# A change to a kernel

A Trainium2 kernel in raw Bass. Each change is traced through the code before it is run; then its result is given, and at the end why.

## The inputs

From the reference program:

~~~python
D_MODEL = 1024
BATCH = 1
SEQ = 512
DEPTH = 1
HEAD_DIM = 64
RWKV_HEADS = 4
RWKV_N = 64
RWKV_W = RWKV_HEADS * RWKV_N
RWKV_DECAY_RANK = 64
RWKV_AAA_RANK = 64
RWKV_GATE_RANK = 128
RWKV_LN_EPS = 64e-5
MLSTM_HEADS = 4
MLSTM_DV = 64
MLSTM_DK = 32
MLSTM_W = MLSTM_HEADS * MLSTM_DV
MLSTM_CONV = 4
MLSTM_CHUNK = 64
GATE_SOFTCAP = 15.0
SWA_Q_HEADS = 4
SWA_KV_HEADS = 2
SWA_WINDOW = 128
SWA_W = SWA_Q_HEADS * HEAD_DIM
SWA_KV_W = SWA_KV_HEADS * HEAD_DIM
FOX_HEADS = 4
FOX_W = FOX_HEADS * HEAD_DIM
ATTN_BLOCK = 128
REL_BUCKETS = 32
REL_MAX_DIST = 128
D_FF = 2816
FFN_CONV = 3
NORM_EPS = 1e-6
RWKV_SPLITS = (RWKV_W, RWKV_W, RWKV_W, RWKV_DECAY_RANK, RWKV_AAA_RANK, RWKV_GATE_RANK)
MLSTM_SPLITS = (2 * MLSTM_HEADS * MLSTM_DK, MLSTM_W, MLSTM_W, MLSTM_HEADS, MLSTM_HEADS)
SWA_SPLITS = (SWA_W, SWA_KV_W, SWA_KV_W)
FOX_SPLITS = (FOX_W, FOX_W, FOX_W, FOX_HEADS)
GROUP_SPLITS = (sum(RWKV_SPLITS), sum(MLSTM_SPLITS), sum(SWA_SPLITS), sum(FOX_SPLITS))
CHUNK = 64
def setup_inputs(seed=0):
    out = dict(first_inputs(seed))
    for name, value in second_inputs(seed + 1).items():
        if name != "x":
            out[name + "_2"] = value
    return out
def setup_inputs(seed=0):
    import zlib
    import numpy as np
    out = dict(_drawn_inputs(seed))
    spreads = {}
    factors = {'rwkv_w_up': 3.314,
     'rwkv_ln_b': 5.078,
     'mlstm_conv_b': 2.866,
     'mlstm_b_i': 8.0,
     'swa_sinks': 8.0,
     'ffn_conv_b': 4.006,
     'ffn1_norm_2': 8.0,
     'mix_norm_2': 3.45,
     'b_a_2': 61.751,
     'gla_out_norm_2': 64.0,
     'ffn2_norm_2': 31.92,
     'final_norm_2': 7.455}
    for name, (base, spread) in spreads.items():
        noise = np.random.default_rng([zlib.crc32(name.encode()), seed]).standard_normal(out[name].shape)
        drawn = base * np.exp(spread * noise) if base else spread * noise
        out[name] = jnp.asarray(drawn.astype(out[name].dtype))
    for name, factor in factors.items():
        out[name] = (out[name] * factor).astype(out[name].dtype)
    return out
~~~

## The kernel

This version passes the check below. Parts that the changes do not touch are left out, as marked.

~~~python
import math
from contextlib import ExitStack
import numpy as np
import concourse.bass as bass
from concourse import mybir
F = mybir.dt.float32
R = mybir.dt.float32r
ALU = mybir.AluOpType
ACT = mybir.ActivationFunctionType
AX = mybir.AxisListType
MUL, ADD, SUB, MAX, MIN = ALU.mult, ALU.add, ALU.subtract, ALU.max, ALU.min
T = 512
NEG = -1.0e30
class Queue:
    def __init__(self, nc, ctx, name):
        self.name = name
        self.sem = ctx.enter_context(nc.semaphore("s_" + name))
        self.items, self.n, self.passed = [], 0, {}
    def wait(self, *points):
        for d in points:
            if isinstance(d, list):
                self.wait(*d)
            elif d is not None and self.passed.get(id(d[0]), 0) < d[1]:
                self.passed[id(d[0])] = d[1]
                self.items.append((None, d[0], d[1]))
    def do(self, fn, *points):
        self.n += 1
        self.put(fn, self.sem, 1, *points)
        return (self.sem, self.n)
    def put(self, fn, sem, by, *points):
        self.wait(*points)
        self.items.append((fn, sem, by))
    def quiet(self, fn, *points):
        self.put(fn, None, 0, *points)
    def dma(self, fn, counter, *points):
        counter.n += 16
        self.put(fn, counter.sem, 16, *points)
        return (counter.sem, counter.n)
    def run(self, eng):
        for fn, sem, by in self.items:
            if fn is None:
                eng.wait_ge(sem, by)
            elif sem is None:
                fn(eng)
            else:
                fn(eng).then_inc(sem, by)
class Counter:
    def __init__(self, nc, ctx, name):
        self.sem, self.n = ctx.enter_context(nc.semaphore("d_" + name)), 0
class Bank:
    def __init__(self, nc, ctx, name):
        self.t = ctx.enter_context(nc.psum_tensor(name, [128, 512], F))
        self.free = None
class Banks:
    def __init__(self, banks):
        self.banks, self.i = banks, 0
    def next(self):
        b = self.banks[self.i % len(self.banks)]
        self.i += 1
        return b
class Prog:
    def __init__(self, nc, ctx):
        self.nc, self.ctx = nc, ctx
        self.pe = Queue(nc, ctx, "pe")
        self.av = Queue(nc, ctx, "act")
        self.dv = Queue(nc, ctx, "dve")
        self.po = Queue(nc, ctx, "pool")
        self.count = 0
    def sb(self, ctx, shape, dt=F):
        self.count += 1
        return ctx.enter_context(self.nc.sbuf_tensor(f"t{self.count}", list(shape), dt))
    def counter(self):
        self.count += 1
        return Counter(self.nc, self.ctx, f"c{self.count}")
    def act(self, out, in_, func, *deps, bias=0.0, scale=1.0, accum=None):
        return self.av.do(lambda e: e.activation(out, in_, func, bias=bias, scale=scale,
                                                 **({} if accum is None else {"accum_out": accum})), *deps)
    def copy(self, out, in_, *deps, q=None):
        if q is None or q is self.av:
            return self.av.do(lambda e: e.activation(out, in_, ACT.Copy), *deps)
        return q.do(lambda e: e.tensor_copy(out, in_), *deps)
    def tt(self, out, a, b, op, *deps, q=None):
        return (q or self.dv).do(lambda e: e.tensor_tensor(out, a, b, op), *deps)
    def ts(self, out, a, s1, s2, op0, op1, *deps, q=None):
        if s2 is None:
            return (q or self.dv).do(lambda e: e.tensor_scalar(out, a, s1, None, op0), *deps)
        return (q or self.dv).do(lambda e: e.tensor_scalar(out, a, s1, s2, op0, op1), *deps)
    def stt(self, out, a, s, b, op0, op1, *deps):
        return self.dv.do(lambda e: e.scalar_tensor_tensor(out=out, in0=a, scalar=s, in1=b, op0=op0, op1=op1), *deps)
    def reduce(self, out, in_, op, *deps):
        return self.dv.do(lambda e: e.tensor_reduce(out, in_, AX.X, op), *deps)
    def recip(self, out, in_, *deps):
        return self.dv.do(lambda e: e.reciprocal(out, in_), *deps)
    def scan(self, out, d0, d1, init, op0, op1, *deps):
        return self.dv.do(lambda e: e.tensor_tensor_scan(out, d0, d1, init, op0, op1), *deps)
    def mset(self, out, v, *deps, q=None):
        return (q or self.po).do(lambda e: e.memset(out, v), *deps)
    def mm(self, out, w, x, start, stop, *deps, last=False):
        fn = lambda e: e.matmul(out, w, x, start=start, stop=stop, skip_group_check=True)
        return self.pe.do(fn, *deps) if last else self.pe.quiet(fn, *deps)
    def tr(self, out, in_, ident, *deps, last=False):
        fn = lambda e: e.transpose(out, in_, ident)
        return self.pe.do(fn, *deps) if last else self.pe.quiet(fn, *deps)
RAW, CUT = 2, 6
class Stream:
    def __init__(self, p, ctx, units):
        sem = lambda n: ctx.enter_context(p.nc.semaphore(n))
        self.p, self.units = p, units
        self.raw = [p.sb(ctx, [128, 1024]) for _ in range(RAW)]
        self.hi = [p.sb(ctx, [128, 512], R) for _ in range(CUT)]
        self.lo = [p.sb(ctx, [128, 512], R) for _ in range(CUT)]
        self.s_load = [sem(f"s_load{n}") for n in range(RAW)]
        self.s_head, self.s_tail, self.s_used = sem("s_head"), sem("s_tail"), sem("s_used")
        self.pieces = [(u, h, min(h + 4, nk) - h) for u, (_, nk) in enumerate(units) for h in range(0, nk, 4)]
        self.cut = self.at = 0
    def loads(self, sp, others):
        cut = np.cumsum([(nk + 3) // 4 for _, nk in self.units])
        for u, (src, nk) in enumerate(self.units):
            if u == 1:
                others(sp)
            if u >= RAW:
                sp.wait_ge(self.s_tail, int(cut[u - RAW]))
            sp.dma_start(self.raw[u % RAW][:, 0:nk * 128], src).then_inc(self.s_load[u % RAW], 16)
        for n in range(min(RAW, len(self.units))):
            sp.wait_ge(self.s_load[n], 16 * len(range(n, len(self.units), RAW)))
    def ahead(self, n):
        for i in range(self.cut, min(self.at + n, len(self.pieces))):
            self.split(i)
            self.cut = i + 1
    def split(self, i):
        u, h, nk = self.pieces[i]
        raw = self.raw[u % RAW][:, h * 128:(h + nk) * 128]
        hi, lo = self.hi[i % CUT][:, 0:nk * 128], self.lo[i % CUT][:, 0:nk * 128]
        self.p.av.put(lambda e: e.activation(hi, raw, ACT.Copy), self.s_head, 1,
                         (self.s_load[u % RAW], 16 * (u // RAW + 1)), (self.s_used, i - CUT + 1))
        self.p.dv.put(lambda e: e.tensor_tensor(lo, raw, hi.bitcast(F), SUB), self.s_tail, 1,
                         (self.s_head, i + 1))
    def product(self, *args):
        g = self.parts(*args)
        while True:
            try:
                next(g)
            except StopIteration as end:
                return end.value
    def pair(self, outs, xh, xl, *free):
        g = self.pair_steps(outs, xh, lambda k: xl[k], *free)
        while True:
            try:
                next(g)
            except StopIteration as end:
                return end.value
    def pair_steps(self, outs, xh, xl, *free):
        pe, at = self.p.pe, self.at
        self.ahead(CUT - 1)
        for k in range(8):
            while xl(k)[1] is None:
                yield
            for u in range(2):
                i = at + 2 * u + k // 4
                hi = self.hi[i % CUT][:, (k % 4) * 128:(k % 4) * 128 + 128]
                lo = self.lo[i % CUT][:, (k % 4) * 128:(k % 4) * 128 + 128]
                ops = [(hi, xh[k]), (hi, xl(k)[0]), (lo, xh[k])]
                signal = 1 if (k == 3 and u == 0) or (k == 7 and u == 0) else 2 if k == 7 else 0
                pe.wait((self.s_tail, i + 1), *free)
                for n, (w, x) in enumerate(ops):
                    fn = lambda e, o=outs[u], w=w, x=x, a=(k == 0 and n == 0), z=(k == 7 and n == 2): e.matmul(
                        o, w, x, start=a, stop=z, skip_group_check=True)
                    if n >= 3 - signal:
                        pe.put(fn, self.s_used, 1, xl(k)[1])
                    else:
                        pe.quiet(fn, xl(k)[1])
            yield
        self.at += 4
        self.ahead(CUT - 1)
        return (self.s_used, at + 2), (self.s_used, at + 4)
    def parts(self, out, units, xh, xl, *free):
        pe = self.p.pe
        total = sum(self.units[self.pieces[self.at][0] + j][1] for j in range(units))
        k = 0
        while k < total:
            self.ahead(CUT - 1)
            i = self.at
            pe.wait((self.s_tail, i + 1), *free)
            nk = self.pieces[i][2]
            for j in range(nk):
                hi = self.hi[i % CUT][:, j * 128:j * 128 + 128]
                lo = self.lo[i % CUT][:, j * 128:j * 128 + 128]
                self.p.mm(out, hi, xh[k], k == 0, False, xl[k][1])
                self.p.mm(out, hi, xl[k][0], False, False)
                if j < nk - 1:
                    self.p.mm(out, lo, xh[k], False, False)
                else:
                    x, stop = xh[k], k == total - 1
                    pe.put(lambda e, lo=lo, x=x, stop=stop: e.matmul(out, lo, x, start=False, stop=stop,
                                                                        skip_group_check=True), self.s_used, 1)
                k += 1
            self.at += 1
            if k < total:
                yield
        return (self.s_used, self.at)
class Begun:
    def __init__(self, rms, extra):
        self.rms, self.extra, self.done, self.third = rms, extra, [], None
    def product(self, W, banks, xh, xl):
        if self.rms:
            two = [banks.next(), banks.next()]
            m = W.pair([b.t[:, :] for b in two], xh, xl, *[b.free for b in two])
            self.done = list(zip(two, m))
            yield
            self.third = W.parts(self.extra.t[:, :], 1, xh, xl, self.extra.free)
            next(self.third)
            self.rms()
            self.rms = None
        if self.done:
            return self.done.pop(0)
        if self.third:
            g, self.third = self.third, None
            m = yield from g
            return self.extra, m
        b = banks.next()
        m = yield from W.parts(b.t[:, :], 1, xh, xl, b.free)
        return b, m
def pipeline(groups):
    groups, live = list(groups), []
    while groups or live:
        if groups:
            live += groups.pop(0)
        for g in list(live):
            try:
                next(g)
            except StopIteration:
                live.remove(g)
        yield
def drive(gens):
    live = list(gens)
    while live:
        for g in list(live):
            try:
                next(g)
            except StopIteration:
                live.remove(g)
VEC = ["norm_mix_pre", "norm_mix_post", "norm_ffn_pre", "norm_ffn_post", "rwkv_mu", "rwkv_w0", "rwkv_a0",
       "rwkv_k_k", "rwkv_k_a", "rwkv_r_k", "rwkv_ln_w", "rwkv_ln_b", "mlstm_conv_w", "mlstm_conv_b",
       "mlstm_norm", "ffn_conv_w", "ffn_conv_b", "ffn1_norm_2", "mix_norm_2", "b_a_2", "gla_out_norm_2",
       "conv_w_2", "ffn2_norm_2", "final_norm_2", "gate_bias", "sinks"]
WID = {"norm_mix_pre": 8, "norm_mix_post": 8, "norm_ffn_pre": 8, "norm_ffn_post": 8, "rwkv_mu": 8,
       "rwkv_w0": 2, "rwkv_a0": 2, "rwkv_k_k": 2, "rwkv_k_a": 2, "rwkv_r_k": 2, "rwkv_ln_w": 2,
       "rwkv_ln_b": 2, "mlstm_conv_w": 8, "mlstm_conv_b": 2, "mlstm_norm": 2, "ffn_conv_w": 66,
       "ffn_conv_b": 22, "ffn1_norm_2": 8, "mix_norm_2": 8, "b_a_2": 2, "gla_out_norm_2": 1,
       "conv_w_2": 12, "ffn2_norm_2": 8, "final_norm_2": 8, "gate_bias": 1, "sinks": 4}
POS, _at = {}, 0
for _n in VEC:
    POS[_n] = _at
    _at += WID[_n]
NVEC = _at
CST = {"ident": 128, "ones": 128, "bones": 128,
       "m64": 64, "reset64": 512,
       "flip": 128, "upS": 128, "upI": 128, "loM": 7 * 128, "upM0": 128, "neg": 128,
       "reset128": 512, "onehot": 384, "negrow": 384}
CPOS, _at = {}, 0
for _n, _w in CST.items():
    CPOS[_n] = _at
    _at += _w
NCST = _at
CA = CPOS["m64"]
CB = CPOS["flip"]
def constants():
    c = np.zeros((128, NCST), np.float32)
    i = np.arange(128)
    p, f = i[:, None], i[None, :]
    def put(name, a, off=0):
        c[0:a.shape[0], CPOS[name] + off:CPOS[name] + off + a.shape[1]] = a
    put("ident", (p == f) * 1.0)
    put("ones", np.ones((128, 128)))
    put("bones", (p // 64 == f // 64) * 1.0)
    put("m64", (p % 64 <= i[None, 0:64]) * 1.0)
    t = np.arange(512)[None, :]
    put("reset64", np.broadcast_to((t % 64 != 0) * 1.0, (128, 512)))
    put("reset128", np.broadcast_to((t % 128 != 0) * 1.0, (128, 512)))
    put("flip", (p + f == 127) * 1.0)
    put("upS", (p < f) * 1.0)
    put("upI", (p <= f) * 1.0)
    for n in range(7):
        s = 1 << n
        off = (p // (2 * s) == f // (2 * s)) & (p % (2 * s) >= s) & (f % (2 * s) < s)
        put("loM", off * 1.0, n * 128)
        if n == 0:
            put("upM0", off.T * 1.0)
    put("neg", np.where(f > p, NEG, 0.0))
    dist = 255 - np.arange(384)
    d = np.clip(dist, 0, 127)
    large = 16 + (np.log(np.maximum(d, 1).astype(np.float32) / 16) / math.log(128 / 16) * 16).astype(np.int32)
    bucket = np.where(d < 16, d, np.minimum(large, 31))
    inside = (dist >= 0) & (dist < 128)
    put("onehot", ((bucket[None, :] == np.arange(32)[:, None]) & inside[None, :]) * 1.0)
    put("negrow", np.broadcast_to(np.where(inside, 0.0, NEG), (4, 384)))
    return c
def mixer1(p, A, bank, W, pk, cA, col, hH, hL, rB, state, rstd_of, tap):
    ident, ones, bones = (cA[:, CPOS[n]:CPOS[n] + 128] for n in ("ident", "ones", "bones"))
    HALF = [slice(0, 64), slice(64, 128)]
    def four(ap, w=128):
        return ap.rearrange("p (q t) -> p q t", q=4)
    def every(ap, two, w):
        return ap.rearrange("p (n two w) -> p n two w", two=2, w=w)[:, :, two, :]
    def over(mask, n=4):
        return mask.unsqueeze(1).broadcast_to([128, n, 128])
    def run(xh, xl, fence, scratch, sq, acc):
        ctx = ExitStack()
        tile = lambda w=T: p.sb(ctx, [128, w])
        tmp = [tile() for _ in range(7)]
        Bn = tile()
# ... lines 312 to 318 left out
        C = {n: cb[:, CPOS[n] - CB:CPOS[n] - CB + CST[n]] for n in ("flip", "upS", "upI", "loM", "upM0", "neg",
# ... lines 320 to 341 left out
        VX = tile(1024)
        PP = tile(1280)
        O = [tile(256) for _ in range(2)]
        TR, UT, hb = tile(), tile(144), tile(1024)
        sm = tile(72)
        Y = {}
# ... lines 348 to 351 left out
            def product():
                b, m = yield from begun.product(W, pb, xh, xl)
                end["pe"] = m
                return b, m
            def plain(dst, *deps):
                b, m = yield from product()
                b.free = end["rB"] = t = p.tt(dst, b.t[:, :], rB[:, :], MUL, m, state["rB"], *deps)
                return t
            def halves(tiles, *deps):
                b, m = yield from product()
                for a in range(2):
                    t = p.stt(tiles[a][HALF[a], :], b.t[HALF[a], :], 0.125, rB[HALF[a], :], MUL, MUL, m,
                              state["rB"], *deps)
                b.free = end["rB"] = t
                return t
            def padded():
                b, m = yield from product()
                s = slot[0] = 1 - slot[0]
                b.free = end["rB"] = t = p.tt(zp[s][:, 3:], b.t[:, :], rB[:, :], MUL, m, state["rB"], zpf[s])
                return s, t
            def shifted(dst, i):
                s, t = yield from padded()
                a = p.act(dst[:, :], zp[s][:, 3:], ACT.Copy, t, scale=par[:, i:i + 1])
                yield
                zpf[s] = t = p.stt(dst[:, :], zp[s][:, 2:T + 2], col("rwkv_mu", i), dst[:, :], MUL, ADD, a)
                return t
# ... lines 378 to 422 left out
        def conv(n):
            while ("conv", n) not in tok:
                yield
            s, t = tok["conv", n]
            dst = mk if n else mq
            w = [col("mlstm_conv_w", 2 * i + n) for i in range(4)]
            a = p.act(dst[:, :], zp[s][:, 3:], ACT.Identity, t, scale=w[3], bias=col("mlstm_conv_b", n))
            yield
            for i in (2, 1, 0):
                a = p.stt(dst[:, :], zp[s][:, i:i + T], w[i], dst[:, :], MUL, ADD, a)
                yield
            tok["mk" if n else "mq"] = p.act(dst[:, :], dst[:, :], ACT.Silu, a)
        ab = Banks([bank[4], bank[5], bank[6], bank[7]])
        P, PT = [sq[0], sq[1]], [acc, PP]
        pfree, tfree = [None, None], [None, None]
        ofree, oset, count = [None, None], [None, None], [0]
        def block(i, h, terms, width, vs, vt, v, dst, sink, *deps):
# ... lines 440 to 443 left out
            m = None
            for t, (w, x, lo, hi) in enumerate(terms):
                m = p.mm(b.t[:, lo:hi], w, x, t == 0, t == len(terms) - 1, b.free, *deps, last=t == len(terms) - 1)
            a = p.reduce(s0, b.t[:, 0:width], MAX, m)
            if sink is None:
# ... lines 449 to 472 left out
        def turn(i, Yp, ys):
            yield
            b = ab.next()
            for c in range(2):
                m = p.tr(b.t[:, 128 * c:128 * c + 128], O[i % 2][:, 128 * c:128 * c + 128], ident, b.free,
                         oset[i % 2], last=c == 1)
            ofree[i % 2] = m
            for c in range(2):
                t = p.copy(Yp[c][:, 128 * i:128 * i + 128], b.t[:, 128 * c:128 * c + 128], m)
            b.free = Y[ys] = Y[ys + 1] = t
        def tokens(src, dst, ready, *deps):
            b = ab.next()
            for n in range(4):
                m = p.tr(b.t[:, 128 * n:128 * n + 128], src[:, 128 * n:128 * n + 128], ident, ready, b.free,
                         last=n == 3)
            b.free = t = dst(m, b)
            return t
        def blocks_of(block_of, Yp, ys):
            groups = []
            for i in range(4):
                for h in (0, 2):
                    groups.append([block_of(i, h), block_of(i, h + 1)])
                    if h == 0 and i:
                        groups[-1].insert(0, turn(i - 1, Yp, ys))
            return pipeline(groups + [[turn(3, Yp, ys)]])
        def attention():
            while not end:
                yield
            for q in (p.pe, p.dv, p.po):
# ... lines 502 to 514 left out
            tfree[1] = t
            while "gates" not in tok:
                yield
            X, G2 = hb[:, 0:T], hb[:, T:2 * T]
# ... lines 519 to 545 left out
            H = hb
            tH = p.av.dma(lambda e: e.dma_start(H[:, :].rearrange("p (h s) -> p h s", h=4),
                                                bass.AP(scratch, 0, [[1, 128], [384, 4], [1, 256]])), l2, t, a)
            yield
            while "sv" not in tok:
                yield
            yield
            SV = VX[:, 0:T]
            vt = tokens(sv, lambda m, b: p.copy(SV, b.t[:, :], m), tok["sv"])
            def swa_block(i, h):
                s0, width = (0, 128) if i == 0 else (128 * (i - 1), 256)
                kv = h // 2
                q = sqz[h % 2][kv][:, 128 * i:128 * i + 128]
                terms = [(q, sk[:, s0:s0 + width], 0, width),
                         (C["flip"], H[:, 256 * h + 256 - width:256 * h + 256], 0, width)]
                return block(i, h, terms, width, range(s0 // 128, i + 1), vt,
                             lambda n: SV[:, 128 * n + 64 * kv:128 * n + 64 * kv + 64],
                             O[i % 2], col("sinks", h), tok["sq", h % 2], tok["sk"], tH)
            yield from blocks_of(swa_block, ysf[0:2], 4)
            used["swa"] = [(q.sem, q.n) for q in (p.pe, p.dv, p.av)]
            while ("fv", 1) not in tok:
                yield
            yield
            FV = VX[:, 0:1024].rearrange("p (n c) -> p n c", n=4)
# ... lines 570 to 572 left out
            def fox_block(i, h):
                j, a = h // 2, h % 2
                width = 128 * (i + 1)
                terms = [(fqz[j][a][:, 128 * i:128 * i + 128], fk[j][:, 0:width], 0, width),
                         (ident[:, 64 + h:65 + h].broadcast_to([128, 128]), TR[:, 0:width], 0, width),
                         (ident, C["neg"], width - 128, width)]
                return block(i, h, terms, width, range(i + 1), vt, lambda n: FV[:, n, 64 * h:64 * h + 64],
                             O[i % 2], None, tok["fq", j], tok["fk", j], tok["TR"])
            yield from blocks_of(fox_block, ysf[2:4], 6)
            used["fox"] = [(q.sem, q.n) for q in (p.pe, p.dv, p.av)]
        def mlstm():
            while "fox" not in used or ("mv", 1) not in tok or "mk" not in tok or "mq" not in tok:
                yield
            free0, mb = used["fox"], ab
# ... lines 587 to 600 left out
            OM = hb[:, :].rearrange("p (n c) -> p n c", n=4)
            free = {"E": [free0, free0], "P": free0, "GB": free0, "so": free0}
            pt, g = [None] * 4, [None]
            def spread(h):
                b = mb.next()
                m = p.mm(b.t[:, :], ident[:, 96 + h:97 + h].broadcast_to([128, 128]), TR[:, :], True, True,
                         b.free, tok["TR"], last=True)
                b.free = g[0] = p.copy(GB[:, :], b.t[:, :], m, free["GB"])
                yield
# ... lines 610 to 647 left out
            for h in range(4):
                groups += [[spread(h)]] + [[keys(h, k)] for k in range(4)]
                groups[-1].append(product(h))
            yield from pipeline(groups)
            ms, pf = free["so"], free["P"]
# ... lines 653 to 660 left out
            state["sq"], state["acc_read"] = [pf, pfree[1]], tfree[0]
            while ("mo", 1) not in tok:
                yield
            for j in range(2):
# ... lines 665 to 671 left out
            def __init__(self, banks, tiles, small):
                self.banks = banks
                self.tmp, self.Bn = tiles[0:7], tiles[7]
                self.KK, self.RZ = tiles[8:10], tiles[10:12]
                self.Vt, self.Kt, self.Bt, self.NT, self.QB, self.QK = tiles[12:18]
                self.RS, self.SA, self.SS = (small[:, 128 * i:128 * i + 128] for i in range(3))
# ... lines 678 to 680 left out
        def rwkv(j, S):
            rb = Banks(S.banks)
            tmp, Bn, KK, RZ, Vt, Kt, Bt = S.tmp, S.Bn, S.KK, S.RZ, S.Vt, S.Kt, S.Bt
            NT, QB, QK, RS, SA, SS = S.NT, S.QB, S.QK, S.RS, S.SA, S.SS
            al = sm[:, 48 + 4 * j:52 + 4 * j]
            if j == 0:
                while ("rkv", 0, 2) not in tok:
                    yield
                for q in (p.pe, p.dv, p.po):
# ... lines 690 to 695 left out
            else:
                while "proj" not in used or "mq" not in tok or "mk" not in tok:
                    yield
                for q in (p.av, p.dv, p.po):
# ... lines 700 to 778 left out
                def masked(lhs, rhs, dst, mask):
                    b = rb.next()
                    for c in range(4):
                        n = slice(256 * g2 + 128 * (c // 2), 256 * g2 + 128 * (c // 2) + 128)
                        m = p.mm(b.t[:, 128 * c:128 * c + 128], lhs(c % 2)[:, n], rhs(c % 2)[:, n], True, True,
                                 b.free, *toks, last=c == 3)
                    b.free = t = p.tt(four(dst[:, :]), four(b.t[:, :]), over(mask), MUL, m, seq, prepped)
                    return t
# ... lines 787 to 881 left out
        def finish(j, g2, S):
            while ("y", j, g2) not in tok:
                yield
            rb, ty, tv2 = tok["y", j, g2]
# ... lines 886 to 909 left out
        def splits():
            while "S1" not in used or "fox" not in used or any(k not in Y for k in (0, 2, 3)):
                yield
            src = [rkv[0][0], rkv[1][0], mo[0], mo[1]] + ysf
            for k, y in enumerate((0, 2, 3, 4, 5, 6, 7)):
                hl[k] = split_tile(p, hH, hL, k, src[y][:, :], Y[y], used["S1"])
            for g2 in range(2):
                while ("half", 1) not in tok or (g2 == 1 and 1 not in Y):
                    yield
                cs = slice(256 * g2, 256 * g2 + 256)
# ... lines 920 to 922 left out
        def first_out():
            while any(hl[k] is None for k in range(7)):
                yield
            xl = lambda k: (hL[k][:, :], hl[k])
            two = [bank[4], bank[5]]
            m = yield from W.pair_steps([b.t[:, :] for b in two], [t[:, :] for t in hH], xl,
                                        *[b.free for b in two])
            p.first_out = list(zip(two, m))
# ... lines 931 to 938 left out
def split_tile(p, hH, hL, k, src, *deps):
    a = p.copy(hH[k][:, :], src, *deps)
    return p.tt(hL[k][:, :], src, hH[k][:, :].bitcast(F), SUB, a)
def mixer2(p, A, bank, W, pk, cA, col, hH, hL, rB, state, rstd_of, tap):
    ident, ones = (cA[:, CPOS[n]:CPOS[n] + 128] for n in ("ident", "ones"))
    def run(xh, xl):
        ctx = ExitStack()
        tile = lambda w=T: p.sb(ctx, [128, w])
        m64 = tile(64)
        reset = tile(T)
# ... lines 949 to 955 left out
        Y = z[9:13] + [tile() for _ in range(4)]
# ... lines 957 to 963 left out
            def one(dst, *deps):
                b, m = yield from begun.product(W, pb, xh, xl)
                b.free = t = p.tt(dst, b.t[:, :], rB[:, :], MUL, m, state["rB"], *deps)
                end["pe"], end["rB"] = m, t
                return t
# ... lines 969 to 997 left out
        B = [tile() for _ in range(2)]
        D = [tile() for _ in range(2)]
        E = [tile() for _ in range(2)]
        QX, QH = ([[tile() for _ in range(2)] for _ in range(2)] for _ in range(2))
        KH = k
        KX = [tile(2048) for _ in range(2)]
        PT = [tile(1024) for _ in range(2)]
        KT = [[tile() for _ in range(2)] for _ in range(2)]
        VT = [tile(), v[0], v[1], v[2]]
        S = KX
        dec = tile(16)
        def clear():
            kz = [p.mset(t[:, :], 0.0, state.get("x_pe")) for t in KX]
            for j in range(2):
                for a in range(2):
                    o = slice(64 - 64 * a, 128 - 64 * a)
                    for t in (QX, QH, KT):
                        zpad = p.mset(t[j][a][o, :], 0.0, state.get("x_pe"), q=p.dv)
                zpad = p.mset(PT[j][:, :], 0.0, state.get("x_pe"), q=p.dv)
            tok.update(kz=kz, zpad=zpad)
        def rates(j):
            while "zpad" not in tok or zt[0] is None:
                yield
            for _ in range(3):
# ... lines 1022 to 1039 left out
        def keys(j):
            while Bt[j] is None or zt[3 + j] is None:
                yield
            kz, zpad = tok["kz"], tok["zpad"]
# ... lines 1044 to 1049 left out
            def decay(n, a0, a1, clamp):
                d = p.tt(D4 if n == 0 else D[j][:, 0:8 * n].rearrange("p (c t) -> p c t", c=8), a0, a1, SUB,
                         Bt[j], dfree[j])
                w = T if n == 0 else 8 * n
                if clamp:
                    d = p.ts(D[j][:, 0:w], D[j][:, 0:w], 1280.0, None, MIN, None, d)
                yield
                e = dfree[j] = p.act(E[j][:, 0:w], D[j][:, 0:w], ACT.Exp, d, efree[j], scale=1.0 / 16)
                yield
                return e
# ... lines 1060 to 1102 left out
        def values():
            for h in range(4):
                while zt[5 + h] is None:
                    yield
                b = gb.next()
                for n in range(4):
                    m = p.tr(b.t[:, 128 * n:128 * n + 128], v[h][:, 128 * n:128 * n + 128], ident, zt[5 + h],
                             b.free, last=n == 3)
                b.free = vtt[h] = p.copy(VT[h][:, :], b.t[:, :], m)
                yield
        def states(j):
            while ktt[j] is None or vtt[2 * j + 1] is None:
                yield
            yield
# ... lines 1117 to 1137 left out
        def head(h):
            j, hh = h // 2, h % 2
            while st[j][7] is None or "silu" not in end:
                yield
            for _ in range(1 + hh):
# ... lines 1143 to 1162 left out
            Yt[h] = p.tt(g[h][:, :], O[:, :], rs[:, :], MUL, t, a)
            while "split" not in end:
                yield
            hl[4 + h] = split_tile(p, hH, hL, 4 + h, g[h][:, :], end["pe"], Yt[h])
# ... lines 1167 to 1173 left out
def build(nc, A, out, stages=(1, 2, 3, 4, 5, 6), taps=None):
    with ExitStack() as ctx:
        p = Prog(nc, ctx)
        bank = [Bank(nc, ctx, f"bank{i}") for i in range(8)]
        def units_of(w, ks):
            n, _, k, _ = w.shape
            res = []
            for c in range(n):
                for k0 in range(0, k, ks):
                    k1 = min(k0 + ks, k)
                    res.append((w[c, :, k0:k1, :].rearrange("p k c -> p (k c)"), k1 - k0))
            return res
        def pairs(a, b):
            return [x for ab in zip(a, b) for x in ab]
# ... lines 1188 to 1195 left out
        units = [u for s in stages for u in order[s]]
        pk = p.sb(ctx, [128, NVEC])
        cA = p.sb(ctx, [128, CA])
        eps = p.sb(ctx, [128, 3])
        p.sb(ctx, [128, (2048 - (nc.sbuf_base + 31) // 32 * 32 % 2048) // 4])
        hH = [p.sb(ctx, [128, T], R) for _ in range(8)]
        hL = [p.sb(ctx, [128, T], R) for _ in range(8)]
        p.h_at = nc.sbuf_base - 16 * 4 * T
        rB = p.sb(ctx, [128, T])
        sq = [p.sb(ctx, [128, T]) for _ in range(2)]
        acc, acc2 = p.sb(ctx, [128, T]), p.sb(ctx, [128, T])
        ident, ones, bones = (cA[:, CPOS[n]:CPOS[n] + 128] for n in ("ident", "ones", "bones"))
        scratch = nc.dram_tensor("bias_rows", (4, 384), F)
        small = p.counter()
        p.av.dma(lambda e: e.dma_start(pk[:, :], A["pk"]), small)
        have = p.av.dma(lambda e: e.dma_start(cA[:, :], A["cst"][:, 0:CA]), small)
        W = Stream(p, ctx, units)
        ldx = [p.counter() for _ in range(8)]
        xctx = ExitStack()
        xt = [p.sb(xctx, [128, T]) for _ in range(8)]
        first = list(xt)
        def load_x(sp):
            for k in range(8):
                sp.dma_start(first[k][:, :], A["xt"][k * 128:(k + 1) * 128, :]).then_inc(ldx[k].sem, 16)
        xtok = [(c.sem, 16) for c in ldx]
        def col(name, i=0, r=slice(0, 128)):
            return pk[r, POS[name] + i:POS[name] + i + 1]
# ... lines 1223 to 1228 left out
        def square_in(k, src, *deps):
            q, sum_, last = (p.dv, acc2, "acc2") if k % 2 else (p.po, acc, "acc")
            if k < 2:
                a = state[last] = p.act(sum_[:, :], src, ACT.Square, state.get("acc_read"), *deps)
                return a
            s = sq[k % 2]
            a = p.act(s[:, :], src, ACT.Square, state["sq"][k % 2], *deps)
            state[last] = state["sq"][k % 2] = p.tt(sum_[:, :], sum_[:, :], s[:, :], ADD, a, state[last], q=q)
            return a
        def rstd_of(psum, mean, eps_, dst, ready, old):
            a = p.act(dst, psum, ACT.Ln, ready, old, scale=mean, bias=eps_)
            return a, p.act(dst, dst, ACT.Exp, a, scale=-0.5)
        def finish_norm(b):
            p.act(eps[:, 2:3], eps[:, 0:1], ACT.Ln)
            p.mm(b.t[:, :], ones, acc[:, :], True, False, state["acc"], b.free)
            m = p.mm(b.t[:, :], ones, acc2[:, :], False, True, state["acc2"], last=True)
            state["acc_read"] = m
            b.free, state["rB"] = rstd_of(b.t[:, :], 1.0 / 1024, eps[:, 0:1], rB[:, :], m, state.get("rB_read"))
        def head(k, gain):
            return p.act(hH[k][:, :], xt[k][:, :], ACT.Copy, xtok[k], state["h"][k], scale=col(gain, k))
        def tail(k, gain, a):
            return p.stt(hL[k][:, :], xt[k][:, :], col(gain, k), hH[k][:, :].bitcast(F), MUL, SUB, a)
        def pre_norm(gain, b):
            for k in range(8):
                if made[k] is None:
                    made[k] = tail(k, gain, head(k, gain))
            W.ahead(CUT)
            for k in range(8):
                if not squared[k]:
                    square_in(k, xt[k][:, :], xtok[k])
            p.rms = lambda: finish_norm(b)
            hl = list(made)
            made[:], squared[:] = [None] * 8, [False] * 8
            return [hH[k][:, :] for k in range(8)], [(hL[k][:, :], hl[k]) for k in range(8)]
        made, squared = [None] * 8, [False] * 8
        def ffn(gain, conv, half, post, then):
            xh, xl = pre_norm(gain, bank[7])
            with ExitStack() as fx:
                fH = [p.sb(fx, [128, T], R) for _ in range(22)]
                fL = [p.sb(fx, [128, T], R) for _ in range(22)]
                fl = []
                tx = ExitStack()
                off = 2 if conv else 0
                ga = [p.sb(tx, [128, off + T]) for _ in range(2)]
                cc = [p.sb(tx, [128, T]) for _ in range(2)]
                uu = [p.sb(tx, [128, T]) for _ in range(2)]
                zero = [p.mset(g[:, 0:off], 0.0, state.get("x_pe")) for g in ga] if conv else [None, None]
                last = [[None] * 3, [None] * 3]
                for f in range(22):
# ... lines 1278 to 1304 left out
                    last[s][1], last[s][2] = tf, tl
                    fl.append(tl)
                state["h"] = [mu] * 8
                state["rB_read"] = tu
                tx.close()
                yx = ExitStack()
                y = [p.sb(yx, [128, T]) for _ in range(8)] if post else None
                yt = []
                for n in range(8):
# ... lines 1314 to 1316 left out
                    if post:
                        square_in(n, b.t[:, :], m)
                        b.free = t = p.act(y[n][:, :], b.t[:, :], ACT.Copy, m, scale=col(post, n))
                        yt.append(t)
                    else:
                        b.free = xtok[n] = p.stt(xt[n][:, :], b.t[:, :], half, xt[n][:, :], MUL, ADD, m, xtok[n])
# ... lines 1323 to 1330 left out
        def add_post(then, y, yt, b):
            W.ahead(CUT)
            finish_norm(b)
            heads = []
            for n in range(8):
                a = p.tt(y[n][:, :], y[n][:, :], rB[:, :], MUL, yt[n], state["rB"])
                xtok[n] = p.tt(xt[n][:, :], xt[n][:, :], y[n][:, :], ADD, a, xtok[n], q=p.dv if n % 4 == 0 else p.po)
                heads.append(head(n, then))
                if n:
                    made[n - 1] = tail(n - 1, then, heads[n - 1])
            made[7] = tail(7, then, heads[7])
            state["rB_read"] = a
        def project_out(post, hl, then):
            xh, xl = [t[:, :] for t in hH], [(hL[k][:, :], hl[k]) for k in range(8)]
            with ExitStack() as yx:
                y = [p.sb(yx, [128, T]) for _ in range(8)] if post else None
                yt = []
                for n in range(8):
# ... lines 1349 to 1353 left out
                    if post:
                        square_in(n, b.t[:, :], m)
                        b.free = t = p.act(y[n][:, :], b.t[:, :], ACT.Copy, m, scale=col(post, n))
                        yt.append(t)
                    else:
                        b.free = xtok[n] = p.tt(xt[n][:, :], b.t[:, :], xt[n][:, :], ADD, m, xtok[n])
# ... lines 1360 to 1366 left out
        def done_all():
            return [(q.sem, q.n) for q in (p.pe, p.av, p.dv, p.po)]
        def tap(name, ap, tok):
            if taps is not None and name in taps:
                p.av.dma(lambda e: e.dma_start(taps[name], ap), p.counter(), tok)
        def tap_y(name, Y, Yt):
            if taps is not None and name in taps:
                tapc = p.counter()
                for k in range(8):
                    if Yt[k] is not None:
                        tok = p.av.dma(lambda e, k=k: e.dma_start(taps[name][k * 128:(k + 1) * 128, :], Y[k][:, :]),
                                       tapc, Yt[k])
                for q in (p.pe, p.av, p.dv, p.po):
                    q.wait(tok)
# ... lines 1381 to 1385 left out
        if 1 in stages:
# ... lines 1387 to 1391 left out
            xctx = ExitStack()
            xt[:] = [p.sb(xctx, [128, T]) for _ in range(8)]
            tok, reload = None, p.counter()
            for k in range(8):
# ... lines 1396 to 1432 left out
def blocks(w, columns=None):
    import numpy as np
    w = np.asarray(w)
    if columns is not None:
        wide = np.zeros((w.shape[0], len(columns)), w.dtype)
        at = np.array([i for i, c in enumerate(columns) if c >= 0])
        wide[:, at] = w[:, [c for c in columns if c >= 0]]
        w = wide
    k, n = w.shape
    return np.ascontiguousarray(w.reshape(k // 128, 128, n // 128, 128).transpose(2, 1, 0, 3))
def columns_1():
    def block(*starts, w=64):
        return [i for s in starts for i in range(s, s + w)]
    b, c, d = 1024, 1024 + 776, 1024 + 776 + 512
    gates = [-1] * 128
    for h in range(4):
        gates[h] = b + 768 + h
        gates[32 + h] = b + 772 + h
        gates[64 + h] = d + 768 + h
    return (block(768, 896, 0, 256, 512, w=128) + gates + block(c, c + 128, c + 64, c + 192)
            + block(c + 256, c + 384, w=128) + block(128, 384, 640, w=128) + block(d, w=768) + block(b, w=768))
def columns_2():
    cols = [1536 + i for i in range(16)] + [-1] * 112 + list(range(0, 1536))
    for i in range(4):
        for base in (1552, 2576, 2064):
            cols += list(range(base + 128 * i, base + 128 * i + 128))
    return cols
# ... lines 1460 to 1463 left out
    def put(name, a):
        a = np.asarray(a).reshape(-1, 128).T
        vec[:, POS[name]:POS[name] + a.shape[1]] = a
# ... lines 1467 to 1488 left out
def kernel(**inputs):
# ... lines 1490 to 1495 left out
    for name, a in arrays(inputs).items():
        data[f"in_{name}"] = a
        A[name] = nc.dram_tensor(f"in_{name}", a.shape, _mybir.dt.from_np(a.dtype), kind="ExternalInput").ap()
    out = nc.dram_tensor("out_xt", (1024, 512), _mybir.dt.float32, kind="ExternalOutput").ap()
# ... lines 1500 to 1503 left out
~~~

## The check

Each version is built for the chip and then run in the instruction-level simulator with its race detector on. The run must end, and the outputs must be finite and agree with the reference within bounds. A version can fail by a data race, a semaphore race, a deadlock, NaN or inf, wrong values, a read of memory that it has not written, or a refusal by the build. The simulator fills memory that was never written with NaN and refuses most reads of bytes that still belong to an earlier tile.

## Change 1, to the kernel above

~~~diff
--- before.py
+++ after.py
@@ -102,13 +102,19 @@
         fn = lambda e: e.transpose(out, in_, ident)
         return self.pe.do(fn, *deps) if last else self.pe.quiet(fn, *deps)
 RAW, CUT = 2, 6
+STEP = [0, 32, 64, 96, 128, 160, 192, 256, 320, 384, 416, 480]
 class Stream:
     def __init__(self, p, ctx, units):
         sem = lambda n: ctx.enter_context(p.nc.semaphore(n))
         self.p, self.units = p, units
         self.raw = [p.sb(ctx, [128, 1024]) for _ in range(RAW)]
-        self.hi = [p.sb(ctx, [128, 512], R) for _ in range(CUT)]
-        self.lo = [p.sb(ctx, [128, 512], R) for _ in range(CUT)]
+        self.hi, self.lo = [], []
+        for n in range(2 * CUT):
+            while p.nc.sbuf_base % 512 != STEP[n]:
+                p.sb(ctx, [128, 4])
+            (self.hi if n < CUT else self.lo).append(p.sb(ctx, [128, 512], R))
+        while p.nc.sbuf_base % 2048:
+            p.sb(ctx, [128, 4])
         self.s_load = [sem(f"s_load{n}") for n in range(RAW)]
         self.s_head, self.s_tail, self.s_used = sem("s_head"), sem("s_tail"), sem("s_used")
         self.pieces = [(u, h, min(h + 4, nk) - h) for u, (_, nk) in enumerate(units) for h in range(0, nk, 4)]
~~~

### Trace

1. The diff has three hunks of content.
   - A module list `STEP` of 12 byte offsets, 0 to 480, all multiples of 32.
   - `self.hi` and `self.lo` become empty lists, filled by one loop over n = 0..11. Before each tile, filler tiles `[128, 4]` are allocated while `p.nc.sbuf_base % 512 != STEP[n]`.
   - After the loop, fillers are allocated until `sbuf_base % 2048` is 0. No instruction, semaphore, PSUM bank or index changes.

2. List contents. With `CUT` = 6, n = 0..5 goes to `self.hi` and n = 6..11 to `self.lo`, so each holds six tiles `[128, 512]` of R. `split` reads `self.hi[i % CUT]` and `self.lo[i % CUT]`, indices 0..5, exactly as before. `STEP` has 12 entries and `STEP[11]` = 480 is the last one read.

3. Starting base. In `build`, `p.sb(ctx, [128, (2048 - ...) // 4])` brings the base to a multiple of 2048. Then come 16 tiles `hH`/`hL`, `rB`, two `sq`, `acc` and `acc2`, each 512 * 4 = 2048 bytes. The raw DRAM tensor takes no SBUF. `Stream` first takes two raw tiles of 4096 bytes. The base at n = 0 is therefore 0 modulo 2048 and the first while does not run.

4. First trips. hi[0] lies at offset 0 and ends at 0 modulo 512, because 2048 is a multiple of 512. For n = 1 the target is 32. A filler asks for 4 * 4 = 16 bytes. If sizes are rounded up to 32, one filler reaches 32; if addresses are not rounded, two reach it.

5. Can the while miss its target? If only the start of a tile is rounded to 32, and the base keeps the raw end, the base goes 16, 48, 80 and never meets 32; fillers would then exhaust SBUF and the build would refuse. The expression `(nc.sbuf_base + 31) // 32 * 32` tolerates a base off 32, as after `eps` with 12 bytes. It also holds when the base is always rounded, so it does not decide between the cases. The Trainium skill does not say how raw allocation rounds. This remains an open risk, not a finding.

6. Middle and last trips, given a step of 16 or 32. At n = 6 the base is 192 after hi[5] at 160 plus fillers; wait: STEP[5] = 160 and STEP[6] = 192, so lo[0] starts at 192. At n = 7 the target 256 needs 64 bytes more. At n = 11 the target 480 follows 416. Targets rise throughout, so no wrap past 512 occurs. After lo[5] the base is 480 modulo 2048, since twelve tiles make 24576 = 12 * 2048 bytes. The closing loop adds 1568 bytes.

7. Space. Growth is 480 + 1568 = 2048 bytes per partition. The ffn phase, as printed, holds about 4 KiB of constants and pad, 32 for hH/hL, 10 for rB, sq and acc, 8 raw, 24 cut, 16 xt, 88 for fH/fL, and y of 16: 198 KiB, now 200, against about 208 usable. The mixers' totals cannot be formed because their tile lists are partly left out.

8. Does anything depend on the old addresses? `p.h_at = nc.sbuf_base - 16 * 4 * T` is computed before `Stream`, so it is unchanged. Tiles allocated later keep their offset modulo 2048 and merely move up by 2048 bytes. Any left-out line with an address based on `p.h_at` still points at hH/hL.

9. Operand legality. The sub-512 offsets are multiples of 32, hence of 4, so the fp32 operands meet the element alignment stated by the SBUF page of the Trainium skill. All tiles start at partition 0, so VectorE's two inputs `raw` and `hi.bitcast(F)` stay in one quadrant.

10. Unwritten bytes and ordering. Fillers are neither read nor written. hi is written by ScalarE under `s_head`, lo by VectorE under `s_tail`; reuse waits on `(self.s_used, i - CUT + 1)`, all untouched. The fillers come from `ctx`, the same stack as the tiles, so release order is preserved. Extra `p.count` only changes names, which stay unique.

11. Weighing. Data flow and synchronization are identical; the riskiest point is the filler loop's rounding, with mixer space second, both of which would be met as a build refusal. No printed line makes either certain, and every target is a multiple of 32 reachable under a size-rounding or unrounded allocator. The forecast is a pass.

Verdict before the run: it passes the check (chance of passing: 66 in 100).

### Result

The version was refused by the build.

~~~text
AssertionError: ran out of SBUF while allocating tensor t4893 (dt.float32[128, 4]); need 16B, have 16B (base=229328, top=229344)
  line 1506, in kernel: build(nc, A, out)
  line 1218, in build: W = Stream(p, ctx, units)
  line 114, in __init__: p.sb(ctx, [128, 4])
  line 71, in sb: return ctx.enter_context(self.nc.sbuf_tensor(f"t{self.count}", list(shape), dt))
~~~

## Why change 1 failed

Another version passed the same check. Against the failing version:

~~~diff
--- before.py
+++ after.py
@@ -102,7 +102,7 @@
         fn = lambda e: e.transpose(out, in_, ident)
         return self.pe.do(fn, *deps) if last else self.pe.quiet(fn, *deps)
 RAW, CUT = 2, 6
-STEP = [0, 32, 64, 96, 128, 160, 192, 256, 320, 384, 416, 480]
+STEP = [32 * n for n in range(2 * CUT)]
 class Stream:
     def __init__(self, p, ctx, units):
         sem = lambda n: ctx.enter_context(p.nc.semaphore(n))
@@ -110,11 +110,9 @@
         self.raw = [p.sb(ctx, [128, 1024]) for _ in range(RAW)]
         self.hi, self.lo = [], []
         for n in range(2 * CUT):
-            while p.nc.sbuf_base % 512 != STEP[n]:
-                p.sb(ctx, [128, 4])
+            while (p.nc.sbuf_base + 31) // 32 * 32 % 512 != STEP[n]:
+                p.sb(ctx, [128, 8])
             (self.hi if n < CUT else self.lo).append(p.sb(ctx, [128, 512], R))
-        while p.nc.sbuf_base % 2048:
-            p.sb(ctx, [128, 4])
         self.s_load = [sem(f"s_load{n}") for n in range(RAW)]
         self.s_head, self.s_tail, self.s_used = sem("s_head"), sem("s_tail"), sem("s_used")
         self.pieces = [(u, h, min(h + 4, nk) - h) for u, (_, nk) in enumerate(units) for h in range(0, nk, 4)]
~~~

The alignment loop never reaches its target. `while p.nc.sbuf_base % 512 != STEP[n]:` tests the raw end of the last tile, while `p.sb(ctx, [128, 4])` adds 16 bytes from a start rounded up to 32.

The message shows that rule: 16 bytes are needed and 229344 - 229328 = 16 remain, yet the request fails. 229328 is 16 modulo 32, so the start rounds up to 229344, the top.

The base is a multiple of 2048 at n = 0, so hi[0] needs no filler. At n = 1 the target is 32. The fillers leave the base at 16, 48, 80 and so on, always 16 modulo 32, while every entry of `STEP` is a multiple of 32. The loop allocates until SBUF is full; line 114 of the traceback is this loop's `p.sb`.

The repair cures it. `(p.nc.sbuf_base + 31) // 32 * 32 % 512` tests the start the next tile will get, and `[128, 8]` is 32 bytes, so each filler advances exactly one step. The removed `while p.nc.sbuf_base % 2048:` with 16-byte fillers had the same defect. The new `STEP` list only changes the spacing; the old targets, also multiples of 32, would be reachable too (not run).

The rule comes from the message and from the rounding in `build`.

On a chip. The build refuses this version, so no program exists and nothing reaches a chip.

The trace in hindsight. Step 5 described this exact failure, "the base goes 16, 48, 80 and never meets 32", then called it an open risk because the expression in `build` "also holds when the base is always rounded". That was the wrong turn. `(nc.sbuf_base + 31) // 32 * 32` stands right after `eps`, 12 bytes per partition. Rounding there is needed only if the base keeps a raw end, and it gives the right pad only if the next tile starts at a multiple of 32. Under size rounding it would be idle; under no rounding the pad would miss its 2048 boundary.

Step 4 had listed only two allocators, one filler or two, and left out this third. Step 11 then judged reachability "under a size-rounding or unrounded allocator", dropping the case step 5 had raised. Step 6 rested on the same premise, so its 480 and 1568 bytes were never reached, nor was step 7's 2048 bytes of growth. Step 8's "merely move up by 2048 bytes" falls with that growth; the rest of steps 8 to 10 stands but does not bear on the refusal.

To carry over. When a change pads SBUF in a loop until the raw base meets a target, work out the base after each filler using the allocator's start rounding, which other alignment code in the same kernel may reveal. A filler smaller than that rounding can leave the base on a residue that never matches.
